# A change to a kernel

A Trainium2 kernel in Tile for eight cores. Each change is traced through the code before it is run; then its result is given, and at the end why.

## The inputs

From the reference program:

~~~python
D_MODEL = 1024
BATCH = 1
SEQ = 512
DEPTH = 2
N_MIXERS = 2
N_SSM_LAYERS = (DEPTH + 1) // 2
N_ATTN_LAYERS = DEPTH // 2
N_SUB = 3
D_FF = 2816
SSM_EXPAND = 2
D_INNER = SSM_EXPAND * D_MODEL
SSM_HEADDIM = 64
SSM_HEADS = D_INNER // SSM_HEADDIM
SSM_GROUPS = 4
SSM_STATE = 128
CONV_WIDTH = 3
CHUNK = 128
CONV_CH = D_INNER + 2 * SSM_GROUPS * SSM_STATE
SSM_IN = D_INNER + CONV_CH + 2 * SSM_HEADS
DA_HEADS = 8
DA_HEAD_DIM = 64
DA_V_DIM = 2 * DA_HEAD_DIM
DA_QK = DA_HEADS * 2 * DA_HEAD_DIM
DA_QKV = 2 * DA_QK + DA_HEADS * DA_V_DIM
Q_BLOCK = 128
ALPHA = (2 * DEPTH) ** 0.25
BETA = (8 * DEPTH) ** -0.25
LN_EPS = 1e-5
kernel_name = "hybrid_ssd_diffattn_macaron_deepnorm_adaln"
_drawn_inputs = setup_float32
def setup_float32(seed: int = 0) -> dict:
    key = jax.random.key(0)
    ks = jax.random.split(key, 24)
    f32 = jnp.float32
    nrm = lambda k, s, sc: jax.random.normal(k, s, f32) * sc
    NS, NA, H = N_SSM_LAYERS, N_ATTN_LAYERS, SSM_HEADS
    dt0 = jnp.exp(jax.random.uniform(ks[12], (NS, 2, H), f32) * (math.log(0.1) - math.log(0.001)) + math.log(0.001))
    return {
        "x": nrm(ks[0], (BATCH, SEQ, D_MODEL), 1.0),
        "c": nrm(ks[1], (BATCH, D_MODEL), 1.0),
        "ada_w": nrm(ks[2], (DEPTH, D_MODEL, N_SUB * 3 * D_MODEL), 0.1 * D_MODEL ** -0.5),
        "ada_b": nrm(ks[3], (DEPTH, N_SUB * 3 * D_MODEL), 0.01),
        "ln_g": 1.0 + nrm(ks[4], (DEPTH, N_SUB, D_MODEL), 0.01),
        "ln_b": nrm(ks[5], (DEPTH, N_SUB, D_MODEL), 0.01),
        "ffn_w_gate": nrm(ks[6], (DEPTH, 2, D_MODEL, D_FF), D_MODEL ** -0.5),
        "ffn_w_up": nrm(ks[7], (DEPTH, 2, D_MODEL, D_FF), D_MODEL ** -0.5),
        "ffn_w_down": nrm(ks[8], (DEPTH, 2, D_FF, D_MODEL), BETA * D_FF ** -0.5),
        "ssm_w_in": nrm(ks[9], (NS, D_MODEL, SSM_IN), D_MODEL ** -0.5),
        "ssm_conv_w": nrm(ks[10], (NS, CONV_WIDTH, CONV_CH), CONV_WIDTH ** -0.5),
        "ssm_conv_b": nrm(ks[11], (NS, CONV_CH), 0.01),
        "ssm_dt_bias": dt0 + jnp.log(-jnp.expm1(-dt0)),
        "ssm_a_log": jnp.log(jax.random.uniform(ks[13], (NS, 2, H), f32, 1.0, 16.0)),
        "ssm_d": 1.0 + nrm(ks[14], (NS, H), 0.01),
        "ssm_norm_g": 1.0 + nrm(ks[15], (NS, D_INNER), 0.01),
        "ssm_w_out": nrm(ks[16], (NS, D_INNER, D_MODEL), BETA * D_INNER ** -0.5),
        "attn_w_qkv": nrm(ks[17], (NA, D_MODEL, DA_QKV), D_MODEL ** -0.5),
        "attn_lambda": nrm(ks[18], (NA, 4, DA_HEAD_DIM), 0.1),
        "attn_subln_g": 1.0 + nrm(ks[19], (NA, DA_V_DIM), 0.01),
        "attn_w_out": nrm(ks[20], (NA, DA_HEADS * DA_V_DIM, D_MODEL), BETA * (DA_HEADS * DA_V_DIM) ** -0.5),
    }
def setup_float32(seed=0):
    import zlib
    import numpy as np
    out = dict(_drawn_inputs(seed))
    spreads = {}
    factors = {'ada_b': 4.031, 'ssm_conv_b': 8.0, 'ssm_d': 8.0, 'ssm_norm_g': 8.0, 'attn_subln_g': 8.0}
    for name, (base, spread) in spreads.items():
        noise = np.random.default_rng([zlib.crc32(name.encode()), seed]).standard_normal(out[name].shape)
        drawn = base * np.exp(spread * noise) if base else spread * noise
        out[name] = __import__('jax').numpy.asarray(drawn.astype(out[name].dtype))
    for name, factor in factors.items():
        out[name] = (out[name] * factor).astype(out[name].dtype)
    return out
def setup_inputs():
    return {k: jnp.asarray(v).astype(jnp.bfloat16) for k, v in setup_float32(0).items()}
~~~

## The kernel

This version passes the check below. Parts that the changes do not touch are left out, as marked.

~~~python
import math
import numpy as np
import ml_dtypes
from concourse import mybir
import concourse.bass as bass
BF = mybir.dt.bfloat16
F32 = mybir.dt.float32
ACT = mybir.ActivationFunctionType
ALU = mybir.AluOpType
AX = mybir.AxisListType
A8 = ("core_a", "core_b", "hbm")
GROUPS = [list(range(8))]
# ... lines 13 to 30 left out
def kernel(tc, ins, outs):
    nc = tc.nc
    from contextlib import ExitStack
# ... lines 34 to 37 left out
def weave(order, **gens):
    for name in order:
        next(gens[name], None)
    for g in gens.values():
        for _ in g:
            pass
class Kernel:
    def __init__(self, tc, nc, ins, outs, es):
        self.tc, self.nc, self.ins, self.outs = tc, nc, ins, outs
# ... lines 47 to 49 left out
        self.wk = es.enter_context(tc.sbuf_pool(name="wk", bufs=1))
        self.sm = es.enter_context(tc.sbuf_pool(name="sm", bufs=4))
        self.ps = es.enter_context(tc.psum_pool(name="ps", bufs=1))
    def psum(self, tag, shape, dt=F32):
        return self.ps.tile(shape, dt, name="ps_" + tag, tag=tag, bufs={"mm": 3, "y": 3}.get(tag, 1))
    def ld(self, out, in_):
        ins = self.nc.sync.dma_start(out=out, in_=in_)
        if self.gate_ins is not None:
# ... lines 58 to 60 left out
    def mark(self, ins):
        self.gate_ins = ins
    def next_loads(self, n):
        for _ in range(min(n, len(self.pend))):
            self.pend.pop(0)()
    def loads_first(self):
        nc, ins, wp, const, ld = self.nc, self.ins, self.wp, self.const, self.ld
# ... lines 68 to 97 left out
        ins, ld = self.ins, self.ld
# ... lines 99 to 107 left out
    def load_small(self, part):
        nc, ins, const, ld, pid = self.nc, self.ins, self.const, self.ld, self.pid
# ... lines 110 to 118 left out
        elif part == 1:
# ... lines 120 to 133 left out
    def load_attn_small(self):
        nc, ins, const, ld, pid = self.nc, self.ins, self.const, self.ld, self.pid
# ... lines 136 to 138 left out
        self.slope = const.tile([128, 1], F32, name="slope")
        ld(self.slope[:], stab[bass.ds(pid, 1), 0].partition_broadcast(128))
    def load_ssm(self):
        ins, wp, ld, pid = self.ins, self.wp, self.ld, self.pid
# ... lines 143 to 153 left out
            lambda: ld(self.wB[:], kp(wi[0, :, bass.ds(g2 * 128 + 4096, 128)])),
            lambda: ld(self.wC[:], kp(wi[0, :, bass.ds(g2 * 128 + 4608, 128)])),
            lambda: ld(self.wx[:], kp(wi[0, :, bass.ds(pid * 256 + 2048, 256)])),
            lambda: ld(self.wz[:], kp(wi[0, :, bass.ds(pid * 256, 256)])),
        ]
    def load_wso(self):
        self.ld(self.wso[:], self.ins["ssm_w_out"][0].rearrange("(k p) f -> p k f", p=128))
    def load_attn(self, part):
        wq, pid = self.ins["attn_w_qkv"], self.pid
        if part == 0:
            self.wqkv = [self.wp.tile([128, 8, 128], BF, name="wqkv%d" % j) for j in range(3)]
        if part < 3:
            self.ld(self.wqkv[part][:], wq[0, :, bass.ds(pid * 128 + 1024 * part, 128)].rearrange("(k p) f -> p k f", p=128))
        else:
            self.wao = self.wp.tile([128, 1024], BF, name="wao")
            self.ld(self.wao[:], self.ins["attn_w_out"][0])
    def consts(self):
        nc, const = self.nc, self.const
        self.ident = self.cst[:, 0:128]
        self.triF = self.cst[:, 128:256]
        self.triB = self.cst[:, 256:384]
        self.ones = const.tile([128, 128], BF, name="ones")
        nc.vector.memset(self.ones[:], 1.0)
        self.keep = const.tile([128, 512], BF, name="keep")
        nc.vector.memset(self.keep[:], 1.0)
        self.avg = const.tile([128, 128], BF, name="avg")
        nc.vector.memset(self.avg[:], 1.0 / 1024)
        self.chl = const.tile([128, 2], BF, name="chl")
        cf = const.tile([128, 1], F32, name="cf")
        nc.scalar.activation(cf[:], self.cT[:], ACT.Silu)
        nc.vector.tensor_copy(self.chl[:, 0:1], cf[:])
# ... lines 185 to 192 stand in the diff
        nc = self.nc
        n = (72, 72, 115)[r]
        p = self.psum("t", [128, 128], BF)
        nc.tensor.transpose(p[:, 0:n], self.rows[r][0:n, :], self.cst[0:n, 0:n])
        v = self.const.tile([128, n], F32, name="vec%d" % r)
        nc.vector.tensor_copy(v[:], p[:, 0:n])
        self.vec[r] = v
    def ada(self, l, b0, b1, step=100, tag="t"):
        nc = self.nc
        n = b1 - b0
        p = self.psum(tag, [128, 72, 2])
        for b in range(n):
            nc.tensor.matmul(p[:, b, :], self.aw[l][:, (b0 + b) * 128 : (b0 + b + 1) * 128], self.chl[:], start=True, stop=True)
            if b % step == step - 1 and b + 1 < n:
                yield
        part = self.const.tile([128, n], F32, name="part%d_%d" % (l, b0))
        self.last_part = nc.vector.tensor_reduce(out=part[:], in_=p[:, 0:n, :], axis=AX.X, op=ALU.add)
        allp = self.const.tile([128, 8, n], F32, name="allp%d_%d" % (l, b0))
        self.allgather(allp, part, "M")
        yield
        red = self.const.tile([128, n], F32, name="red%d_%d" % (l, b0))
        nc.vector.tensor_reduce(out=red[:], in_=allp[:].rearrange("p r b -> p b r"), axis=AX.X, op=ALU.add)
        nc.vector.tensor_tensor(out=self.mods[l][:, b0:b1], in0=red[:], in1=self.vec[l][:, b0:b1], op=ALU.add)
    def modvec(self, j, i):
        l, s = divmod(j, 3)
        return self.mods[l][:, (s * 3 + i) * 8 : (s * 3 + i + 1) * 8]
    def gate_vec(self, j):
        g = self.const.tile([128, 8], F32, name="gate%d" % j)
        f = 1.0 if j % 3 == 1 else 0.5
        self.nc.vector.tensor_scalar(out=g[:], in0=self.modvec(j, 2), scalar1=1.0, scalar2=f, op0=ALU.add, op1=ALU.mult)
        return g
    def ln_vecs(self, j):
# ... lines 225 to 234 left out
        nc.vector.tensor_scalar(out=m1[:], in0=self.modvec(j + 1, 1), scalar1=1.0, scalar2=None, op0=ALU.add)
        nc.vector.tensor_tensor(out=s[:], in0=g, in1=m1[:], op=ALU.mult)
        nc.vector.tensor_tensor(out=t[:], in0=b, in1=m1[:], op=ALU.mult)
        nc.vector.tensor_tensor(out=t[:], in0=t[:], in1=self.modvec(j + 1, 0), op=ALU.add)
# ... lines 239 to 251 left out
    def first_input(self):
        nc = self.nc
        self.warm(6)
        ada = self.ada(0, 0, 16)
        next(ada)
        self.mark(self.last_part)
# ... lines 258 to 268 left out
        u0 = self.early.tile([128, 8, 512], BF, name="u0")
        def flip(h, tag):
            banks = []
            for q in range(2):
                p = self.psum(tag, [128, 4, 256], BF)
# ... lines 274 to 276 left out
                banks.append(p)
            return banks
        def modulated(h, banks):
            for k in range(4):
                for q in range(2):
                    kk = 4 * q + k
                    o, i = u0[:, kk, h * 256 : (h + 1) * 256], banks[q][:, k, :]
                    if q and k:
                        nc.scalar.activation(o, i, ACT.Identity, bias=self.modvec(0, 0)[:, kk : kk + 1], scale=s[:, kk : kk + 1])
                    else:
                        nc.vector.tensor_scalar(out=o, in0=i, scalar1=s[:, kk : kk + 1], scalar2=self.modvec(0, 0)[:, kk : kk + 1], op0=ALU.mult, op1=ALU.add)
        self.row_vec(0)
        banks = flip(0, "mm")
        self.warm(4)
        for _ in ada:
            pass
        s = self.const.tile([128, 8], F32, name="s_in")
        nc.vector.tensor_scalar(out=s[:], in0=self.modvec(0, 1), scalar1=1.0, scalar2=None, op0=ALU.add)
        modulated(0, banks)
        def rest():
            modulated(1, flip(1, "y"))
            yield
            p = self.psum("t", [128, 8, 64], BF)
            for k in range(8):
                nc.tensor.transpose(p[:, k, :], xown[:, k * 128 : (k + 1) * 128], self.cst[0:64, 0:64])
            for h in range(2):
                xa = self.wk.tile([128, 8, 32], F32, name="xa%d" % h)
                nc.vector.tensor_scalar(out=xa[:], in0=p[:, :, 32 * h : 32 * h + 32], scalar1=ALPHA, scalar2=None, op0=ALU.mult)
                self.res[h] = xa
            yield
        self.res = [None, None]
        return [lambda k, h=h: u0[:, k, h * 256 : (h + 1) * 256] for h in range(2)], rest()
    def rsqrt_start(self, v, n):
        I32 = mybir.dt.int32
        y = self.sm.tile([128, n], F32, name="rs_y%d" % n)
        self.nc.vector.tensor_scalar(out=y[:].bitcast(I32), in0=v[:].bitcast(I32), scalar1=-0.5, scalar2=float(0x5F3759DF), op0=ALU.mult, op1=ALU.add)
        return y
    def rsqrt_steps(self, ys, count=1):
        nc = self.nc
        for _ in range(count):
            ts = [self.sm.tile([128, n], F32, name="rs_t%d" % n) for _, _, n in ys]
# ... lines 318 to 321 left out
            for t, (v, y, n) in zip(ts, ys):
                nc.vector.scalar_tensor_tensor(out=y[:], in0=t[:], scalar=1.5, in1=y[:], op0=ALU.add, op1=ALU.mult)
    def rsqrt(self, v, n):
        y = self.rsqrt_start(v, n)
        self.rsqrt_steps([(v, y, n)], 2)
        return y
# ... lines 328 to 331 left out
    def norm_half(self, j, h, vecs, peer=None):
        nc = self.nc
        rec = self.rec[h]
        z = self.psum("z", [128, 256])
# ... lines 336 to 338 left out
        zf = self.wk.tile([128, 8, 32], F32, name="zf%d" % h)
        nc.vector.tensor_tensor(out=flat(zf), in0=z[:], in1=flat(self.res[h]), op=ALU.add)
        zz = self.wk.tile([128, 2, 256], BF, name="zz%d" % h)
        nc.scalar.activation(zz[:, 1, :], flat(zf), ACT.Square)
        nc.vector.tensor_copy(zz[:, 0, :], flat(zf))
        yield
        st = self.psum("z", [128, 2, 32])
        for k in range(8):
            nc.tensor.matmul(st[:], self.avg[:], zz[:, :, k * 32 : (k + 1) * 32], start=k == 0, stop=k == 7)
        s, t, gA, bA = vecs()
        last = s is None
        bt = lambda v: v.unsqueeze(1).to_broadcast([128, 8, 32])
        bf = lambda v: v.unsqueeze(2).to_broadcast([128, 8, 32])
        mean = self.sm.tile([128, 32], F32, name="mean")
        nc.vector.tensor_copy(mean[:], st[:, 0, :])
        m2 = self.sm.tile([128, 32], F32, name="m2")
        nc.vector.tensor_tensor(out=m2[:], in0=mean[:], in1=mean[:], op=ALU.mult)
        xc = self.wk.tile([128, 8, 32], F32, name="xc%d" % h)
        nc.vector.tensor_tensor(out=xc[:], in0=zf[:], in1=bt(mean[:]), op=ALU.subtract)
        var = self.sm.tile([128, 32], F32, name="var")
        nc.vector.scalar_tensor_tensor(out=var[:], in0=st[:, 1, :], scalar=EPS, in1=m2[:], op0=ALU.add, op1=ALU.subtract)
        y = self.rsqrt_start(var, 32)
        ys = [(var, y, 32)]
        if peer is not None:
            q = peer[0]()
            yq = self.rsqrt_start(q, 2)
            ys.append((q, yq, 2))
        um = self.wk.tile([128, 8, 32], F32, name="um%d" % h)
        nc.vector.tensor_tensor(out=um[:], in0=xc[:], in1=bf(gA if last else s[:]), op=ALU.mult)
        self.rsqrt_steps(ys)
        yield
        self.rsqrt_steps(ys)
        if peer is not None:
            peer[1](yq)
        yield
        nc.vector.tensor_tensor(out=um[:], in0=um[:], in1=bt(y[:]), op=ALU.mult)
        if not last:
            u = self.ex.tile([128, 256], BF, name="u%d" % h)
            nc.vector.tensor_tensor(out=u[:].rearrange("p (a b) -> p a b", a=8), in0=um[:], in1=bf(t[:]), op=ALU.add)
            xa = self.wk.tile([128, 8, 32], F32, name="xa%d" % h)
            uT = self.ex.tile([128, 8, 256], BF, name="uT%d" % h)
# ... lines 380 to 389 stand in the diff
            yield
            return
        xb = self.wk.tile([128, 8, 32], BF, name="xb%d" % h)
        nc.vector.tensor_tensor(out=xb[:], in0=um[:], in1=bf(bA), op=ALU.add)
        yield
        p = self.psum("t", [32, 8, 128], BF)
        for k in range(8):
            nc.tensor.transpose(p[:, k, :], xb[:, k, :], self.ident)
        xo = self.wk.tile([32, 1024], BF, name="xout%d" % h)
        nc.vector.tensor_copy(xo[:], p[:].rearrange("p a b -> p (a b)"))
        xg = self.wp.tile([32, 8, 1024], BF, name="xg%d" % h, tag="aw")
        self.allgather(xg, xo, "AB"[h])
        nc.sync.dma_start(out=self.outs[0][0, h * 256 : (h + 1) * 256, :].rearrange("(r t) d -> t r d", t=32), in_=xg[:])
# ... lines 403 to 424 stand in the diff
                                            in1=g[:, 2 * fp : 2 * fp + 2].unsqueeze(2).unsqueeze(3).to_broadcast([128, 2, 8, 32]), op=ALU.mult)
                if fp == 3 and loads:
                    self.mark(i)
            else:
                for e in range(2):
                    fb = fp * 2 + e
                    nc.scalar.activation(src[:, :, fb * 32 : (fb + 1) * 32], p[:, e, :].rearrange("p (s t) -> p s t", t=32), ACT.Copy, scale=g[:, fb : fb + 1])
            if fp == 3:
                self.send(h, src)
                self.next_loads(loads)
            yield
    def ffn_half(self, j, h, gate):
        nc = self.nc
        l, s = divmod(j, 3)
        wg, wu, wd = self.W[l, s // 2]
        hT = self.wk.tile([128, 3, 256], BF, name="hT%d" % h)
        u = self.u[h]
        N = (128, 128, 96)
        p = {}
        def mms(hb, e):
            n = N[hb]
            if e == 0:
                p[hb] = self.psum("mm", [128, 2, 256])
            w = (wg, wu)[e]
            for k in range(8):
                nc.tensor.matmul(p[hb][:n, e, :], w[:, k, hb * 128 : hb * 128 + n], u(k), start=k == 0, stop=k == 7)
        def act(hb):
            n = N[hb]
            sg = self.wk.tile([128, 256], F32, name="sg", bufs=3)
            nc.scalar.activation(sg[:n], p[hb][:n, 0, :], ACT.Silu)
            nc.vector.tensor_tensor(out=hT[:n, hb, :], in0=sg[:n], in1=p[hb][:n, 1, :], op=ALU.mult)
        if (j, h) == (0, 0):
            for hb in range(3):
                mms(hb, 0)
                yield
            for hb in range(3):
                mms(hb, 1)
                act(hb)
                yield
        else:
            for hb in range(3):
                mms(hb, 0)
                yield
                mms(hb, 1)
                if hb:
                    yield
# ... lines 471 to 477 stand in the diff
        pl = nc.gpsimd
        self.cdiag = const.tile([128, 4, 3, 128], BF, name="cdiag")
        for i in range(4):
            for j in range(3):
                col = 98 + 2 * j + i if i < 2 else (104 + j if i == 2 else 107 + j)
                nc.scalar.activation(self.cdiag[:, i, j, :], self.ident, ACT.Copy, scale=V[:, col : col + 1])
        dcol = const.tile([128, 2], F32, name="dcol")
        for b in range(2):
            for e in range(2):
                pl.tensor_copy(dcol[64 * e : 64 * e + 64, b : b + 1], self.dsk[64 * e : 64 * e + 64, 2 * b + e : 2 * b + e + 1])
        self.ddiag = const.tile([128, 2, 128], BF, name="ddiag")
        for b in range(2):
            nc.scalar.activation(self.ddiag[:, b, :], self.ident, ACT.Copy, scale=dcol[:, b : b + 1])
        self.id8 = const.tile([8, 8], F32, name="id8")
        pl.tensor_copy(self.id8[:], self.cst[0:8, 0:8])
        self.dtbf = const.tile([128, 8], F32, name="dtbf")
        pl.tensor_copy(self.dtbf[:], self.dtb[:])
        self.wdo = const.tile([128, 8, 2, 4], BF, name="wdo")
        nc.gpsimd.tensor_copy(self.wdo[:], self.wdt[:].rearrange("p k (d h) -> p k d h", d=2)[:, :, :, bass.ds(self.pid * 4, 4)])
    def ssm_alloc(self):
        nc, mx = self.nc, self.mx
        self.S = S = {}
        S["raw"] = mx.tile([128, 4, 514], BF, name="raw")
        S["zs"] = mx.tile([128, 2, 512], BF, name="zs")
        S["xc"] = mx.tile([128, 4, 512], BF, name="xc")
        S["yz"] = mx.tile([128, 2, 512], F32, name="yz")
        S["sq"] = mx.tile([128, 2, 512], BF, name="sq")
        S["yn"] = mx.tile([128, 2, 512], BF, name="yn")
        S["Bt"] = mx.tile([128, 4, 128], BF, name="Bt")
        for n in ("dt", "ncs", "wdec", "dtot"):
            S[n] = [mx.tile([128, 2, 8], F32, name="%s%d" % (n, h)) for h in range(2)]
        for n in ("ah", "al"):
            S[n] = [mx.tile([128, 2, 8], BF, name="%s%d" % (n, h)) for h in range(2)]
# ... lines 511 to 516 left out
        for n in ("E", "ec", "xt", "xw", "H", "W", "M", "wv"):
# ... lines 518 to 521 left out
    def ssm_dt(self, h):
        nc = self.nc
        u = self.u[h]
        pd = self.psum("mm", [8, 256])
        for k in range(8):
            nc.tensor.matmul(pd[:], self.wdo[:, k, :, :].rearrange("p d h -> p (d h)"), u(k), start=k == 0, stop=k == 7)
        dsb = self.mwk.tile([8, 256], F32, name="dsb")
        self.S["dsb", h] = dsb
        return nc.vector.tensor_copy(dsb[:], pd[:])
    def ssm_softplus(self, h, between=lambda: None):
        nc, S = self.nc, self.S
        dsb = S["dsb", h]
        pt = self.psum("t", [128, 2, 8])
        for cc in range(2):
            nc.tensor.transpose(pt[:, cc, :], dsb[:, cc * 128 : (cc + 1) * 128], self.id8[:])
        f32t = lambda n: self.mwk.tile([128, 2, 8], F32, name=n)
# ... lines 538 to 540 left out
        nc.vector.tensor_tensor(out=dtr[:], in0=pt[:], in1=bc8(self.dtbf[:]), op=ALU.add)
        nc.vector.scalar_tensor_tensor(out=ab[:], in0=dtr[:], scalar=-1.0, in1=dtr[:], op0=ALU.mult, op1=ALU.max)
        nc.scalar.activation(ab[:], ab[:], ACT.Exp, scale=-1.0)
        nc.scalar.activation(ab[:], ab[:], ACT.Ln, bias=1.0)
        between()
        nc.vector.scalar_tensor_tensor(out=dt[:], in0=dtr[:], scalar=0.0, in1=ab[:], op0=ALU.max, op1=ALU.add)
# ... lines 547 to 549 left out
    def ssm_cumsum(self, h):
        nc, S = self.nc, self.S
        dt, ah, al = S["dt"][h], S["ah"][h], S["al"][h]
        cs = self.psum("t", [128, 2, 2, 8])
# ... lines 554 to 562 left out
        nc.vector.tensor_tensor(out=wdec[:], in0=cs[:, 1], in1=ncs[:], op=ALU.add)
# ... lines 564 to 568 left out
    def ssm_masks(self, h, c2s=(0, 1)):
        nc, S = self.nc, self.S
        tri = (self.triF, self.triB)
        for c2 in c2s:
            m = [self.mwk.tile([128, 4, 128], BF, name="M%d" % d) if d else self.mx.tile([128, 4, 128], BF, name="M%d_%d" % (h, c2)) for d in range(2)]
            for d in range(2):
                i = nc.gpsimd.tensor_tensor(out=m[d][:], in0=tri[d].unsqueeze(1).to_broadcast([128, 4, 128]),
                                        in1=S["dt"][h][:, c2, 4 * d : 4 * d + 4].unsqueeze(2).to_broadcast([128, 4, 128]), op=ALU.mult)
            nc.gpsimd.tensor_tensor(out=m[0][:], in0=m[0][:], in1=m[1][:], op=ALU.add)
            S["M"][2 * h + c2] = m[0]
            if (h, c2) == (0, 0):
                self.mark(i)
                self.next_loads(7)
    def ssm_xbc(self, h, i, p):
        self.nc.scalar.copy(self.S["raw"][:, i : i + 2, 1 + h * 256 : 257 + h * 256], p[:])
    def ssm_conv(self, h):
        nc, S = self.nc, self.S
        V = self.vec[2]
        lo, hi = ((0, 255), (255, 512))[h]
        for i in (2, 3, 0, 1):
            p = self.psum("mm", [128, 257])
            for jj in range(3):
                nc.tensor.matmul(p[:, 0 : hi - lo], self.cdiag[:, i, jj, :], S["raw"][:, i, lo + jj : hi + jj], start=jj == 0, stop=jj == 2)
            nc.scalar.activation(S["xc"][:, i, lo:hi], p[:, 0 : hi - lo], ACT.Silu, bias=V[:, 110 + i : 111 + i])
    def ssm_z_mm(self, h):
        pz = self.psum("mm", [128, 2, 256])
# ... lines 595 to 601 left out
    def ssm_decay(self, cc, tag="mm"):
        nc, S = self.nc, self.S
        h, c2 = divmod(cc, 2)
        tri = (self.triF, self.triB)
        bc = []
        for d in range(2):
            p = self.psum(tag, [128, 4, 128])
            for hh in range(4):
                for n, v in enumerate((S["ah"][h], S["al"][h])):
                    nc.tensor.matmul(p[:, hh, :], v[:, c2, 4 * d + hh : 4 * d + hh + 1].to_broadcast([128, 128]), tri[d], start=n == 0, stop=n == 1)
            bc.append(p)
        S["bc", cc] = bc
    def ssm_t0(self, cc):
        S = self.S
        h, c2 = divmod(cc, 2)
        S[cc, "t1"] = t1 = self.mwk.tile([128, 4, 128], F32, name="t1")
        for hh in range(4):
            self.nc.scalar.activation(t1[:, hh, :], S["bc", cc][0][:, hh, :], ACT.Identity, bias=S["ncs"][h][:, c2, hh : hh + 1])
    def ssm_t1(self, cc):
        nc, S = self.nc, self.S
        h, c2 = divmod(cc, 2)
        bc, ncs = S["bc", cc], S["ncs"][h]
        if (cc, "t1") not in S:
            self.ssm_t0(cc)
        t1 = S[cc, "t1"]
        for hh in range(4):
            nc.vector.scalar_tensor_tensor(out=t1[:, hh, :], in0=bc[1][:, hh, :], scalar=ncs[:, c2, 4 + hh : 5 + hh], in1=t1[:, hh, :], op0=ALU.add, op1=ALU.min)
        S["t1", cc] = t1
    def ssm_exp(self, cc, parts=("ec", "E"), ds=(0, 1)):
        nc, S = self.nc, self.S
        if "ec" in parts:
            for d in ds:
                if (d, cc) in ((0, 0), (1, 3)):
                    continue
                ec = self.mx.tile([128, 4, 128], BF, name="ec%d_%d" % (d, cc))
                nc.scalar.activation(ec[:], S["bc", cc][d][:], ACT.Exp)
                S["ec"][d, cc] = ec
        if "E" in parts:
            E = self.mx.tile([128, 4, 128], BF, name="E%d" % cc)
            nc.scalar.activation(E[:], S["t1", cc][:], ACT.Exp)
            S["E"][cc] = E
    def ssm_em(self, cc):
        self.nc.vector.tensor_tensor(out=self.S["E"][cc][:], in0=self.S["E"][cc][:], in1=self.S["M"][cc][:], op=ALU.mult)
    def ssm_tokens(self, cc):
        nc, S = self.nc, self.S
        sl = slice(cc * 128, (cc + 1) * 128)
        p = self.psum("mm", [128, 384], BF)
        for i in (2, 0, 1):
            nc.tensor.transpose(p[:, i * 128 : (i + 1) * 128], S["xc"][:, i, sl], self.ident)
        S["xt"][cc] = xt = self.mx.tile([128, 3, 128], BF, name="xt%d" % cc)
        nc.scalar.copy(xt[:].rearrange("p a b -> p (a b)"), p[:])
    def ssm_wdecs(self):
        nc, S = self.nc, self.S
# ... lines 655 to 659 left out
        for d, cc, to in ((1, 3, 1), (1, 2, 0), (1, 3, 0), (0, 0, 2), (0, 1, 3), (0, 0, 3)):
            v = self.mx.tile([128, 4], F32, name="wv%d%d%d" % (d, cc, to))
            step = 1 if d == 0 else -1
            nc.gpsimd.tensor_tensor(out=v[:], in0=wv[d, cc, to - step], in1=(f if d == 0 else b)("dtot", to - step), op=ALU.mult)
            wv[d, cc, to] = v[:]
    def ssm_xw(self, d, cc, to, eng):
        S = self.S
        S["xw"][d, cc, to] = xw = self.mwk.tile([128, 4, 64], BF, name="xw%d%d%d" % (d, cc, to), bufs=1)
        eng.tensor_tensor(out=xw[:], in0=S["xt"][cc][:, 0:2, :].rearrange("p a (e d) -> p (a e) d", e=2),
                          in1=S["wv"][d, cc, to].unsqueeze(2).to_broadcast([128, 4, 64]), op=ALU.mult)
    def ssm_states(self, *targets):
        nc, S = self.nc, self.S
        n = len(targets)
        p = self.psum("z", [128, n, 256])
        for i, (d, to) in enumerate(targets):
# ... lines 675 to 677 left out
        hb = self.mx.tile([128, n, 256], BF, name="Hb%d%d" % targets[0])
# ... lines 679 to 681 left out
    def ssm_cb(self, cc):
        nc, S = self.nc, self.S
        sl = slice(cc * 128, (cc + 1) * 128)
        pcb = self.psum("t", [128, 128])
        nc.tensor.matmul(pcb[:], S["xc"][:, 2, sl], S["xc"][:, 3, sl], start=True, stop=True)
        S["cb", cc] = cb = self.mwk.tile([128, 128], BF, name="cb")
        nc.scalar.copy(cb[:], pcb[:])
    def ssm_w(self, cc):
        S = self.S
        S["W"][cc] = S["E"][cc]
        self.nc.vector.tensor_tensor(out=S["W"][cc][:], in0=S["E"][cc][:], in1=S["cb", cc][:].unsqueeze(1).to_broadcast([128, 4, 128]), op=ALU.mult)
    def ssm_ec(self, d, cc, eng):
        S = self.S
        ec = S["ec"][d, cc]
        eng.tensor_tensor(out=ec[:], in0=ec[:], in1=S["xc"][:, 3, cc * 128 : (cc + 1) * 128].unsqueeze(1).to_broadcast([128, 4, 128]), op=ALU.mult)
    def ssm_y(self, cc):
        nc, S = self.nc, self.S
        sl = slice(cc * 128, (cc + 1) * 128)
        y = self.psum("y", [128, 2, 128])
        for b in range(2):
            nc.tensor.matmul(y[:, b, :], self.ddiag[:, b, :], S["xc"][:, b, sl], start=b == 0, stop=False, skip_group_check=True)
# ... lines 703 to 710 left out
        nc.scalar.activation(S["sq"][:, :, sl], S["yz"][:, :, sl], ACT.Square)
    def ssm_ssq(self, h):
        nc, S = self.nc, self.S
        pq = self.psum("z", [128, 2])
        for c2 in range(2):
            cc = 2 * h + c2
            for b in range(2):
                nc.tensor.matmul(pq[:, c2 : c2 + 1], S["sq"][:, b, cc * 128 : (cc + 1) * 128], self.ones[:, 0:1], start=b == 0, stop=b == 1)
        ssq = self.mx.tile([128, 2], F32, name="ssq%d" % h)
        self.last = nc.vector.tensor_copy(ssq[:], pq[:])
        allq = self.mx.tile([128, 8, 2], F32, name="allq%d" % h)
        self.allgather(allq, ssq, "M")
        S["allq", h] = allq
    def ssm_rms_start(self, h):
        nc, S = self.nc, self.S
        allq = S["allq", h]
        q = self.mx.tile([128, 2], F32, name="q%d" % h)
        g0 = (self.pid // 2) * 2
        nc.vector.tensor_reduce(out=q[:], in_=allq[:, bass.ds(g0, 2), :].rearrange("p r c -> p c r"), axis=AX.X, op=ALU.add)
        nc.vector.tensor_scalar(out=q[:], in0=q[:], scalar1=1.0 / 512, scalar2=EPS, op0=ALU.mult, op1=ALU.add)
        return q
    def ssm_rms_rows(self, h, rq):
        nc, S = self.nc, self.S
        rh = self.mx.tile([128, 2], BF, name="rh%d" % h)
        rl = self.mx.tile([128, 2], BF, name="rl%d" % h)
        nc.vector.tensor_copy(rh[:], rq[:])
        nc.vector.tensor_tensor(out=rl[:], in0=rq[:], in1=rh[:], op=ALU.subtract)
        S["rb", h] = rb = self.psum("mm", [128, 2, 128])
        for c2 in range(2):
            for n, v in enumerate((rh, rl)):
                nc.tensor.matmul(rb[:, c2, :], v[:, c2 : c2 + 1].to_broadcast([128, 128]), self.ident, start=n == 0, stop=n == 1)
    def ssm_yn(self, h):
        nc, S = self.nc, self.S
# ... lines 744 to 748 left out
    def ssm_out(self, h, gate, dve):
        hs = slice(h * 256, (h + 1) * 256)
        mats = [(lambda fb, b=b: self.wso[:, b, fb * 128 : (fb + 1) * 128], self.S["yn"][:, b, hs]) for b in range(2)]
        for _ in self.project_out(h, mats, gate, dve):
            pass
    def ssm(self):
        nc, S = self.nc, self.S
# ... lines 756 to 758 left out
        yield
        p = self.psum("mm", [128, 2, 256])
        self.ssm_proj(0, self.wB, 0, p[:, 0, :])
        self.ssm_softplus(0)
        yield
        self.ssm_proj(0, self.wC, 0, p[:, 1, :])
        self.ssm_xbc(0, 2, p)
        yield
        p = self.psum("mm", [128, 2, 256])
        self.ssm_proj(0, self.wx, 0, p[:, 0, :])
        self.ssm_cumsum(0)
        yield
        self.ssm_proj(0, self.wx, 1, p[:, 1, :])
        self.ssm_xbc(0, 0, p)
        yield
        nc.scalar.preload_act_table_set(SILU)
        self.ssm_conv(0)
        yield
# ... lines 777 to 781 left out
        yield
# ... lines 783 to 785 left out
        yield
# ... lines 787 to 793 left out
        p = self.psum("mm", [128, 2, 256])
# ... lines 795 to 800 left out
        p = self.psum("mm", [128, 2, 256])
# ... lines 802 to 828 left out
        yield
        for d, cc, to in ((1, 3, 2), (0, 0, 2), (0, 1, 3), (0, 2, 3)):
# ... lines 831 to 843 left out
        self.ssm_rms_rows(0, self.rsqrt(self.ssm_rms_start(0), 2))
        self.ssm_t1(2)
        self.ssm_yn(0)
        self.ssm_exp(2, ("E",))
        self.ssm_exp(3, ("ec",))
        self.ssm_states((0, 3))
        self.ssm_cb(2)
        self.ssm_t1(3)
        self.ssm_cb(3)
        yield
        self.ssm_exp(3, ("E",))
        for d, cc in ((0, 2), (1, 2), (0, 3)):
            self.ssm_ec(d, cc, G if d == 0 else V)
        self.ssm_em(2)
        self.ssm_w(2)
        self.ssm_em(3)
        self.ssm_w(3)
        self.ssm_y(2)
        yield
        self.ssm_y(3)
        self.ssm_ssq(1)
        yield
    def attn_setup(self):
        nc, const, wk = self.nc, self.const, self.wk
        lp = const.tile([128, 2, 64], F32, name="lp")
        lv = self.lamt[:].rearrange("p (a b) d -> p a b d", b=2)
        nc.vector.tensor_tensor(out=lp[:], in0=lv[:, :, 0, :], in1=lv[:, :, 1, :], op=ALU.mult)
        ls = const.tile([128, 2], F32, name="ls")
        nc.vector.tensor_reduce(out=ls[:], in_=lp[:], axis=AX.X, op=ALU.add)
        nc.scalar.activation(ls[:], ls[:], ACT.Exp)
        yield
        self.nlam = const.tile([128, 1], F32, name="nlam")
        nc.vector.tensor_scalar(out=self.nlam[:], in0=ls[:, 0:1], scalar1=LAM_INIT, scalar2=-1.0, op0=ALU.add, op1=ALU.mult)
# ... lines 877 to 884 stand in the diff
        nc, S = self.nc, self.S
        u = self.u[h]
        hs = slice(h * 256, (h + 1) * 256)
        p = self.psum("mm", [128, 2, 256])
        for e in range(2):
            for k in range(8):
                nc.tensor.matmul(p[:, e, :], self.wqkv[e][:, k, :], u(k), start=k == 0, stop=k == 7)
            if e:
                nc.scalar.copy(S["qk"][:, :, hs], p[:])
            yield
        pv = self.psum("mm", [128, 256])
        for k in range(8):
            nc.tensor.matmul(pv[:], self.wqkv[2][:, k, :], u(k), start=k == 0, stop=k == 7)
        vs = self.mwk.tile([128, 256], BF, name="vs")
        nc.vector.tensor_copy(vs[:], pv[:])
        yield
        p = self.psum("t", [128, 2, 128], BF)
        for cc in range(2):
            nc.tensor.transpose(p[:, cc, :], vs[:, cc * 128 : (cc + 1) * 128], self.ident)
        nc.vector.tensor_copy(S["vt"][:, 2 * h : 2 * h + 2, :], p[:])
        yield
    def attn_mm(self, i, m):
        qk = self.S["qk"]
        self.S["sc", i, m] = sc = self.psum("mm", [128, 512])
        self.nc.tensor.matmul(sc[:], qk[64 * m : 64 * m + 64, 0, i * 128 : (i + 1) * 128], qk[64 * m : 64 * m + 64, 1, :], start=True, stop=True)
    def attn_soft(self, i, m):
# ... lines 911 to 934 stand in the diff
        pt = self.psum("t", [128, 4, 128], BF)
        for jj in range(4):
            nc.tensor.transpose(pt[:, jj, :], w[:, jj * 128 : (jj + 1) * 128], self.ident)
        S["wT", i] = wT = wk.tile([128, 4, 128], BF, name="wT")
        nc.scalar.copy(wT[:], pt[:])
    def attn_o(self, i):
        nc, S = self.nc, self.S
        h, c2 = divmod(i, 2)
        if c2 == 0:
            S["o", h] = self.psum("y" if h else "z", [128, 2, 128])
            S["q", h] = self.mx.tile([128, 2], F32, name="q%d" % h)
        o = S["o", h]
# ... lines 947 to 994 stand in the diff
        self.uT, self.u, self.rec = [None, None], [None, None], [None, None]
        early = tc.sbuf_pool(name="early", bufs=1)
        self.early = early.__enter__()
        self.loads_first()
        self.consts()
        self.u, second = self.first_input()
        V = {}
        gates = {}
        def gate(j):
            def get():
                if j not in gates:
                    gates[j] = self.gate_vec(j)
                return gates[j]
            return get
        def vecs(j):
            def get():
                if j not in V:
                    V[j] = self.ln_vecs(j)
                return V[j]
            return get
        P = self.pend
        P += [lambda: self.load_aw(0, 6144, 9216), self.load_wso]
        P += [lambda p=p: self.load_ffn(0, 1, p) for p in range(3)]
        P += [lambda a=a: self.load_aw(1, a, a + 2304) for a in range(0, 9216, 2304)]
        P += [lambda p=p: self.load_ffn(1, 0, p) for p in range(3)]
        P += [lambda p=p: self.load_attn(p) for p in range(4)]
        P += [lambda p=p: self.load_ffn(1, 1, p) for p in range(3)]
        def ada_mid():
            ada = self.ada(0, 16, 24)
            next(ada)
            self.mark(self.last_part)
            self.load_aw(0, 3072, 6144)
            self.load_small(2)
            self.load_ssm()
            self.load_attn_small()
            yield
            yield from ada
            yield
        def ada_ssm():
            self.row_vec(2)
            ada = self.ada(0, 24, 48)
            next(ada)
            self.mark(self.last_part)
            self.next_loads(4)
            yield
            next(ada, None)
            self.ssm_setup()
            yield
        weave("fffxfafxfaf", f=self.ffn_half(0, 0, gate(0)), a=ada_mid(), x=second)
        weave("faffnfanfffnfn", f=self.ffn_half(0, 1, gate(0)), a=ada_ssm(), n=self.norm_half(0, 0, vecs(0)))
        early.__exit__(None, None, None)
        lam = self.attn_setup()
        with tc.sbuf_pool(name="mx1", bufs=1) as self.mx, tc.sbuf_pool(name="mwk1", bufs=2) as self.mwk:
            self.ssm_alloc()
            next(lam)
            ssm = self.ssm()
            nB, ada = self.norm_half(0, 1, vecs(0)), self.ada(0, 48, 72)
            for g in "sssnsnsnsnasnss":
                next({"s": ssm, "n": nB, "a": ada}[g], None)
            next(ada, None)
            self.row_vec(1)
            vecs(1)()
# ... lines 1057 to 1062 stand in the diff
            next(nA)
# ... lines 1064 to 1069 stand in the diff
            self.ssm_out(1, gate(1), (1, 3))
        self.nc.scalar.preload_act_table_set("silu_and_others")
        next(nA, None)
        weave("ffafbfbfbfbaf", f=self.ffn_half(2, 0, gate(2)), a=ada, b=nB)
        for _ in lam:
            pass
        self.ffn_b(2, gate, vecs)
        self.ffn_a(2, 3, gate, vecs)
        self.ffn_b(3, gate, vecs)
        with tc.sbuf_pool(name="mx4", bufs=1) as self.mx, tc.sbuf_pool(name="mwk4", bufs=2) as self.mwk:
# ... lines 1080 to 1091 stand in the diff
            yield from self.norm_half(j, h, vecs(j))
    def ffn_a(self, i, j, gate, vecs):
        weave("fffnfnfffnfn", f=self.ffn_half(j, 0, gate(j)), n=self.norm_half(i, 1, vecs(i)))
    def ffn_b(self, j, gate, vecs):
        weave("fffnfnfffnfn", f=self.ffn_half(j, 1, gate(j)), n=self.norm_half(j, 0, vecs(j)))
~~~

## The check

Each version is built for the chip and then run in the instruction-level simulator with its race detector on. The run must end, and the outputs must be finite and agree with the reference within bounds. A version can fail by a data race, a semaphore race, a deadlock, NaN or inf, wrong values, a read of memory that it has not written, or a refusal by the build. The simulator fills memory that was never written with NaN and refuses most reads of bytes that still belong to an earlier tile. Tile gives a tile its slot at its first write; tiles of one tag take their slots in the order in which the code first writes them, while other ready work may be reordered; a deadlock over slots is found when the kernel is built.

## Change 1, to the kernel above

~~~diff
--- before.py
+++ after.py
@@ -185,8 +185,8 @@
         nc.vector.tensor_tensor(out=self.chl[:, 1:2], in0=cf[:], in1=self.chl[:, 0:1], op=ALU.subtract)
         self.vec = [None, None, None]
         self.mods = [const.tile([128, 72], F32, name="mods%d" % l) for l in range(2)]
-    def warm(self, n):
-        p = self.psum("t", [128, 512])
+    def warm(self, n, tag="t"):
+        p = self.psum(tag, [128, 512])
         for _ in range(n):
             self.nc.tensor.matmul(p[:], self.ones[:], self.keep[:], start=True, stop=True)
     def row_vec(self, r):
@@ -380,10 +380,7 @@
             self.allgather(uT, u, "AB"[h])
             self.uT[h] = uT
             self.u[h] = lambda k: uT[:, :, k * 32 : (k + 1) * 32]
-            i = nc.gpsimd.tensor_tensor(out=xa[:], in0=xc[:], in1=bt(y[:]), op=ALU.mult)
-            if (j, h) == (2, 0):
-                self.mark(i)
-                self.next_loads(1)
+            nc.gpsimd.tensor_tensor(out=xa[:], in0=xc[:], in1=bt(y[:]), op=ALU.mult)
             nc.gpsimd.tensor_tensor(out=xa[:], in0=xa[:], in1=bf(gA[:]), op=ALU.mult)
             nc.gpsimd.tensor_tensor(out=xa[:], in0=xa[:], in1=bf(bA[:]), op=ALU.add)
             self.res[h] = xa
@@ -403,22 +400,22 @@
     def project_out(self, h, mats, gate, dve=(1, 3), loads=0):
         nc = self.nc
         src = self.ex.tile([128, 8, 256], BF, name="src%d" % h)
-        banks = [self.psum("y", [128, 2, 256]) for _ in range(3)]
         M = len(mats)
+        banks = [self.psum("mm" if M == 3 and fp == 3 else "y", [128, 2, 256]) for fp in range(4 if M == 3 else 3)]
         def mms(p, fp, ns):
             for e in range(2):
                 for n in ns:
                     lt, r = mats[n]
                     nc.tensor.matmul(p[:, e, :], lt(fp * 2 + e), r, start=e == 0 and n == 0, stop=n == M - 1, skip_group_check=True)
         if M == 3:
-            for fp in range(3):
+            for fp in range(4):
                 mms(banks[fp], fp, (0, 1))
         g = gate()
         for fp in range(4):
-            if fp == 3:
+            if fp == len(banks):
                 banks.append(self.psum("y", [128, 2, 256]))
             p = banks[fp]
-            mms(p, fp, (2,) if M == 3 and fp < 3 else range(M))
+            mms(p, fp, (2,) if M == 3 else range(M))
             if fp in dve:
                 o = src[:, :, fp * 64 : fp * 64 + 64].rearrange("p s (e t) -> p e s t", e=2)
                 i = nc.vector.tensor_tensor(out=o, in0=p[:].rearrange("p e (s t) -> p e s t", t=32),
@@ -471,7 +468,7 @@
                 act(hb)
                 yield
         mats = [(lambda fb, hb=hb: wd[: N[hb], hb, fb * 128 : (fb + 1) * 128], hT[: N[hb], hb, :]) for hb in range(3)]
-        yield from self.project_out(h, mats, gate, loads={(0, 1): 2, (2, 0): 2, (2, 1): 2, (3, 0): 2, (3, 1): 3}.get((j, h), 0))
+        yield from self.project_out(h, mats, gate, loads={(0, 1): 2, (2, 0): 3, (2, 1): 2, (3, 0): 2, (3, 1): 3}.get((j, h), 0))
     def ssm_setup(self):
         nc, const = self.nc, self.const
         V = self.vec[2]
@@ -877,8 +874,8 @@
         nc.vector.tensor_tensor(out=self.nlam[:], in0=self.nlam[:], in1=ls[:, 1:2], op=ALU.add)
         self.dist = const.tile([128, 896], F32, name="dist")
         nc.gpsimd.iota(self.dist[:], pattern=[[-1, 896]], base=384, channel_multiplier=1, allow_small_or_imprecise_dtypes=True)
-        nc.vector.scalar_tensor_tensor(out=self.dist[:], in0=self.dist[:], scalar=-1.0, in1=self.dist[:], op0=ALU.mult, op1=ALU.max)
-        nc.vector.tensor_scalar(out=self.dist[:], in0=self.dist[:], scalar1=self.slope[:, 0:1], scalar2=None, op0=ALU.mult)
+        nc.scalar.activation(self.dist[:], self.dist[:], ACT.Abs)
+        nc.scalar.activation(self.dist[:], self.dist[:], ACT.Copy, scale=self.slope[:, 0:1])
         self.subg = const.tile([128, 1], F32, name="subg")
         nc.vector.tensor_scalar(out=self.subg[:], in0=self.vec[2][:, 114:115], scalar1=1.0 - LAM_INIT, scalar2=None, op0=ALU.mult)
     def attn_proj(self, h):
@@ -911,24 +908,25 @@
         nc, S, wk = self.nc, self.S, self.mwk
         if m == 0:
             S["sums", i] = self.sm.tile([128, 2], F32, name="sums")
+            if i % 2 == 0:
+                S["rs", i // 2] = self.mx.tile([128, 2, 2], F32, name="rs%d" % (i // 2))
         s = wk.tile([128, 512], F32, name="s%d" % m)
         mx = self.sm.tile([128, 1], F32, name="mx%d" % m)
         nc.vector.tensor_tensor_reduce(out=s[:], in0=S["sc", i, m][:], in1=self.dist[:, 384 - 128 * i : 896 - 128 * i], scale=-0.125, scalar=3.0e38,
                                        op0=ALU.add, op1=ALU.min, accum_out=mx[:])
         S["pm", i, m] = pm = wk.tile([128, 512], BF, name="pm%d" % m)
         nc.scalar.activation(pm[:], s[:], ACT.Exp, bias=mx[:], scale=-1.0, accum_out=S["sums", i][:, m : m + 1])
-    def attn_r(self, i):
-        nc, S, wk = self.nc, self.S, self.mwk
-        S["rs", i] = rs = self.sm.tile([128, 2], F32, name="rs")
-        nc.vector.reciprocal(rs[:], S["sums", i][:])
-        nc.vector.tensor_scalar(out=rs[:, 1:2], in0=rs[:, 1:2], scalar1=self.nlam[:, 0:1], scalar2=None, op0=ALU.mult)
-        S["at1", i] = t1 = wk.tile([128, 512], BF, name="at1")
-        nc.vector.tensor_scalar(out=t1[:], in0=S["pm", i, 1][:], scalar1=rs[:, 1:2], scalar2=None, op0=ALU.mult)
     def attn_w(self, i):
         nc, S, wk = self.nc, self.S, self.mwk
-        rs, t1 = S["rs", i], S["at1", i]
+        h, c2 = divmod(i, 2)
+        rs = S["rs", h][:, c2, :]
+        nc.vector.reciprocal(rs, S["sums", i][:])
+        c = self.sm.tile([128, 1], F32, name="c")
+        nc.vector.scalar_tensor_tensor(out=c[:], in0=rs[:, 1:2], scalar=self.nlam[:, 0:1], in1=S["sums", i][:, 0:1], op0=ALU.mult, op1=ALU.mult)
+        yield
         S["w", i] = w = wk.tile([128, 512], BF, name="aw_")
-        nc.vector.scalar_tensor_tensor(out=w[:], in0=S["pm", i, 0][:], scalar=rs[:, 0:1], in1=t1[:], op0=ALU.mult, op1=ALU.add)
+        nc.vector.scalar_tensor_tensor(out=w[:], in0=S["pm", i, 1][:], scalar=c[:, 0:1], in1=S["pm", i, 0][:], op0=ALU.mult, op1=ALU.add)
+        yield
     def attn_T(self, i):
         nc, S, wk = self.nc, self.S, self.mwk
         w = S["w", i]
@@ -947,48 +945,62 @@
         for jj in range(4):
             nc.tensor.matmul(o[:, c2, :], S["wT", i][:, jj, :], S["vt"][:, jj, :], start=jj == 0, stop=jj == 3)
         ob = self.mwk.tile([128, 128], F32, name="ob")
-        nc.scalar.activation(ob[:], o[:, c2, :], ACT.Square, accum_out=S["q", h][:, c2 : c2 + 1])
+        nc.scalar.activation(ob[:], o[:, c2, :], ACT.Square, scale=S["rs", h][:, c2, 0:1], accum_out=S["q", h][:, c2 : c2 + 1])
     def attn_norm(self, h):
         nc, S = self.nc, self.S
         q, o = S["q", h], S["o", h]
         nc.vector.tensor_scalar(out=q[:], in0=q[:], scalar1=1.0 / 128, scalar2=EPS, op0=ALU.mult, op1=ALU.add)
-        r = self.rsqrt(q, 2)
+        yield
+        r = self.rsqrt_start(q, 2)
+        yield
+        t = self.sm.tile([128, 2], F32, name="rs_t2")
+        for _ in range(2):
+            nc.vector.tensor_tensor(out=t[:], in0=r[:], in1=r[:], op=ALU.mult)
+            yield
+            nc.vector.scalar_tensor_tensor(out=t[:], in0=t[:], scalar=-0.5, in1=q[:], op0=ALU.mult, op1=ALU.mult)
+            yield
+            nc.vector.scalar_tensor_tensor(out=r[:], in0=t[:], scalar=1.5, in1=r[:], op0=ALU.add, op1=ALU.mult)
+            yield
+        nc.vector.tensor_tensor(out=r[:], in0=r[:], in1=S["rs", h][:, :, 0], op=ALU.mult)
+        yield
         on = self.mwk.tile([128, 2, 128], BF, name="on")
         nc.vector.tensor_tensor(out=on[:], in0=o[:], in1=r[:].unsqueeze(2).to_broadcast([128, 2, 128]), op=ALU.mult)
         po = self.psum("z", [128, 2, 128], BF)
         for c2 in range(2):
             nc.tensor.transpose(po[:, c2, :], on[:, c2, :], self.ident)
         nc.scalar.activation(S["oT"][:, h * 256 : (h + 1) * 256], po[:].rearrange("p a b -> p (a b)"), ACT.Copy, scale=self.subg[:, 0:1])
+        yield
     def attn_out(self, h, gate):
         S = self.S
-        for _ in self.project_out(h, [(lambda fb: self.wao[:, fb * 128 : (fb + 1) * 128], S["oT"][:, h * 256 : (h + 1) * 256])], gate):
+        for _ in self.project_out(h, [(lambda fb: self.wao[:, fb * 128 : (fb + 1) * 128], S["oT"][:, h * 256 : (h + 1) * 256])], gate, () if h else (1, 3)):
             pass
     def attn_rest(self, gate, nA):
-        order = """m00 m01 m10 s00 s01 m11 s10 m20 s11 r0 w0 m21 t0 s20 r1 s21 w1 m30 o0 t1 m31 s30 r2 w2 t2 s31 o1 r3 n0
-                   w3 u0 o2 t3 o3 A A n1 u1 A A A"""
+        order = """m00 m01 m10 s00 s01 m11 k s10 w0 w0 m20 k s11 t0 m21 k s20 w1 w1 o0 s21 m30 t1 k m31 s30 o1 n0 w2 n0 w2 n0 n0 t2 s31
+                   n0 n0 w3 n0 n0 o2 w3 n0 n0 u0 t3 o3 K n1 n1 n1 n1 n1 n1 n1 n1 n1 n1 A A u1 A A A"""
+        step = {}
         for op in order.split():
             a = [int(c) for c in op[1:]]
             if op[0] == "m":
                 self.attn_mm(*a)
             elif op[0] == "s":
                 self.attn_soft(*a)
-            elif op[0] == "r":
-                self.attn_r(*a)
-            elif op[0] == "w":
-                self.attn_w(*a)
             elif op[0] == "t":
                 self.attn_T(*a)
             elif op[0] == "o":
                 self.attn_o(*a)
-            elif op[0] == "n":
-                self.attn_norm(*a)
+            elif op[0] == "k":
+                self.warm(1, "y")
+            elif op[0] == "K":
+                self.warm(4, "mm")
+            elif op[0] in "wn":
+                if op not in step:
+                    step[op] = (self.attn_w if op[0] == "w" else self.attn_norm)(*a)
+                next(step[op])
             elif op[0] == "u":
                 self.attn_out(a[0], gate)
                 if a[0]:
                     self.nc.scalar.preload_act_table_set("silu_and_others")
             else:
-                if nA is None or not hasattr(nA, "__next__"):
-                    nA = nA()
                 next(nA, None)
     def build(self):
         tc = self.tc
@@ -1057,6 +1069,7 @@
             gate(1)()
             next(ssm)
             self.ssm_out(0, gate(1), (1, 3))
+            self.warm(4)
             next(ssm)
             peer = (lambda: self.ssm_rms_start(1), lambda y: self.ssm_rms_rows(1, y))
             nA, nB, ada = self.norm_half(1, 0, vecs(1), peer), self.norm_half(1, 1, vecs(1)), self.ada(1, 0, 72, 36)
@@ -1064,6 +1077,7 @@
             next(ssm)
             next(nA)
             next(ada)
+            self.warm(8, "y")
             next(nA)
             next(nA)
             self.ssm_yn(1)
@@ -1080,12 +1094,21 @@
             self.S = {"qk": self.mx.tile([128, 2, 512], BF, name="qk"), "vt": self.mx.tile([128, 4, 128], BF, name="vt"), "oT": self.mx.tile([128, 512], BF, name="oT")}
             self.nc.scalar.preload_act_table_set("natural_log_exp_and_others")
             weave("ppnpnnn", p=self.attn_proj(0), n=self.norm_half(3, 1, vecs(3)))
+            vecs(4)()
+            gate(4)()
+            self.warm(18)
             for _ in self.attn_proj(1):
                 pass
-            self.attn_rest(gate(4), lambda: self.norm_half(4, 0, vecs(4)))
+            self.attn_rest(gate(4), self.norm_half(4, 0, vecs(4)))
         weave("ffbfbfbfb", f=self.ffn_half(5, 0, gate(5)), b=self.norm_half(4, 1, vecs(4)))
         self.ffn_b(5, gate, vecs)
-        for _ in self.norm_half(5, 1, vecs(5)):
+        last = self.norm_half(5, 1, vecs(5))
+        self.warm(10, "mm")
+        next(last)
+        self.warm(3, "mm")
+        next(last)
+        self.warm(16, "mm")
+        for _ in last:
             pass
     def after_mixer(self, j, vecs):
         for h in range(2):
~~~

### Trace

1. The hunks, in order.
 - `warm` takes a tag.
 - `norm_half` drops the mark and `next_loads(1)` at (2,0).
 - `project_out` gets a fourth early bank, tag "mm", for M == 3.
 - The load count of (2,0) goes from 2 to 3.
 - `dist` gets its absolute value and slope on ScalarE.
 - `attn_soft` allocates `rs0`/`rs1` [128,2,2] in `mx`; `attn_r` goes; `attn_w` becomes a generator with a [128,1] tile `c`.
 - `attn_o` squares with a scale; `attn_norm` becomes a generator; the second `attn_out` passes `dve=()`.
 - `attn_rest` has a new order string with warm ops.
 - `build` gains warms, early `vecs(4)()` and `gate(4)()`, and a hand-stepped last norm.

2. Loads. `P` holds 2+3+4+3+4+3 = 19 entries. The printed pops are 4 (ada_ssm), which take the four loads that `load_ssm` puts in front, 2 (0,1) and 7 (masks), which leaves entry 9 next. Before: (2,0) popped 9 and 10, and the norm popped 11, the `load_ffn(1, 0, 2)` load. Now (2,0) pops 9, 10 and 11. The norm's pop came at its fourth step, when f had made 8 calls in "fffnfnfffnfn"; (2,1) yields 2+3+3 = 8 times before `project_out`, so its pops of 12 and 13 still follow. The order of loads is the same, and `load_ffn(1, 0, 2)` is only earlier. `self.mark(i)` is reached because 3 is in (1, 3).

3. `project_out`, M == 3. The list gives y, y, y, mm, each [128,2,256] fp32 = 2 KiB, one bank. Banks in total: mm 3 + y 3 + t 1 + z 1 = 8. `if fp == len(banks)` compares 3 with 4, so nothing is appended; for M of 1 or 2 the list has 3 entries and the fourth is appended at fp 3.

4. Can the fourth "mm" tile wait for ever? p[0], p[1] and p[2] hold the three slots. The new one needs p[0] back, whose last reader is the multiply in `act(0)`, fed only by earlier matmuls. The two "mm" banks of `flip(0, "mm")` are read by `modulated(0, banks)` before. The fp 3 bank then waits for `g`. For (0,0), string "fffxfafxfaf": the second `a` finishes the ada that writes mods 16 to 24 before the last `f` opens `project_out`. No cycle.

5. Accumulation. In bank 3: e=0,n=0 has start=True and clears the bank's bits; e=0,n=1 adds; e=1,n=0 finds clear bits and overwrites; e=1,n=1 adds; later n=2 adds in both halves with stop. The Trainium skill's PSUM page states exactly this overwrite-where-clear rule. Each fp has its own bank, so no start clears another's bits.

6. `dist`. iota on GpSimd, then `ACT.Abs` in place, then Copy with `scale=self.slope[:, 0:1]`, an fp32 [128,1] operand as `project_out` already gives. The result is slope·|d|. Is abs in the active table? The Trainium skill's page on activation LUTs lists abs among the fillers in every set.

7. Algebra of `attn_w`. Old: pm0/s0 + pm1·nlam/s1. New: c = (1/s1)·nlam·s0 and w = pm1·c + pm0, which is s0 times the old. Then o is s0 times too large per query, and queries lie on o's partitions, because wT is the stationary operand. Square with `scale=S["rs", h][:, c2, 0:1]` gives the sum of (o/s0)²; r is multiplied by `S["rs", h][:, :, 0]`, shape [128,2], before `on`. The old result is restored. The Newton steps repeat t=r², t·(-0.5)·q, (t+1.5)·r twice; the last matches the printed tail of `rsqrt_steps`, whose first lines are left out.

8. Steps per generator. `attn_w` has two yields: w0 w0, w1 w1, w2 n0 w2, and w3 … w3 are two calls each, and each t comes after the second. `attn_norm` yields 1 + 1 + 6 + 1 + 1 = 10. n0 calls: 1, 2 around w2, 3 and 4 before t2, 5 and 6 after s31, 7 and 8 after w3, 9 and 10 before u0: ten. n1: ten between K and A. No StopIteration, and oT is written before u0 and u1.

9. First writes. `rs0` is allocated at s00; w0 writes its c2=0 and w1 its c2=1; o0 reads only c2=0; n0's ninth step reads both, after w1. q0's columns come from o0 and o1, and the first n0 follows o1. For h=1: w2, w3, o2, o3, then n1. Everything read has been written.

10. SBUF slots. pm0 has 2: i=2 at s20 needs i=0 freed by w0's second step, earlier in the string; i=3 at s30 needs w1, earlier. pm1 likewise: s21 after w0, s31 after w1. `sums` has 4 slots and 4 tiles. `rs_t2` and `c` have 4 each. `at1` is gone, so the pool shrinks.

11. PSUM "mm" in attention. m00, m01, m10 fill it; m11 needs s00 (before it), m20 needs s01, m21 needs s10, m30 needs s11, m31 needs s20: all earlier. K follows s31.

12. "y" in attention. The four `k` tiles are written and never read, so their slots return when their matmul ends. Now o2 precedes u0 and keeps one slot until n1's tenth step. Does u0 starve? It uses two slots in turn: fp2 needs fp0 read, which needs only `g`, written by `gate(4)()`. u0 finishes without n1. In "z", o for h=0 is read by `on` before `po` takes the slot; nA starts after n1.

13. The warms in `build`. `self.warm(8, "y")` stands where `ada(1, 0, 72, 36)` holds the only "t" bank across its yield, and tag "y" avoids a self-wait there. `self.warm(4)` on "t" precedes that ada's creation, and the printed t users finish within their own method. `warm(18)` follows a drained weave. The last warms use "mm", free once ffn (5,1) is drained. Some ssm lines are left out; none printed holds "y" at that point.

14. The end of `attn_rest`. `nA` is now the generator itself; it has four yields and gets five A calls, and `next(nA, None)` takes the end. `rec[0]` exists after u0's send. In u1 with `dve=()`, `i` is never read. Of the mods, `vecs(4)` needs only those of layer 1, complete since ffn (2,0).

15. Weighing. No fault was found. The riskiest new access is o2's "y" bank, held across u0's four banks; it closes because each bank of u0 is read with `g` alone. Next is the fp 3 bank in "mm", closed by `act(0)`'s read. The scaling by s0 cancels through `rs`. The forecast is a pass.

Verdict before the run: it passes the check (chance of passing: 87 in 100).

### Result

The version passed the check.

## Why change 1 passed

A near version deadlocked:

~~~text
concourse.bass_interp.DeadlockException: Deadlock detected!
Tile ps_t_1548 (needed by I-1549, InstMatmult from kernel.py::191) is waiting for a slot of tag 't' of pool 'ps' (bufs=1); all of that tag's slots are held by ps_t_1511.
If the tiles on a line above must be live at the same time, raise bufs= for their tag or give some of them another tag.
Core 0, ins I-1550, InstMatmult from kernel.py::191 deadlocked waiting for instruction I-1549, InstMatmult from kernel.py::191 to start in instruction I-1550
Core 0, ins I-1551, InstMatmult from kernel.py::191 deadlocked waiting for instruction I-1550, InstMatmult from kernel.py::191 to start in instruction I-1551
[cut]
~~~

From that version to this one:

~~~diff
--- before.py
+++ after.py
@@ -1078,5 +1078,5 @@
             next(nA)
             next(ada)
-            self.warm(8)
+            self.warm(8, "y")
             next(nA)
             next(nA)
~~~

The easiest place to break is the eight-matmul warm-up beside the adaLN product of the second layer. `self.ada(1, 0, 72, 36)` writes matmuls 0 to 35 into `p = self.psum(tag, [128, 72, 2])` under its default tag "t". It then yields, with matmuls 36 to 71 and the `tensor_reduce` that last reads `p` still to come. By `{"mm": 3, "y": 3}.get(tag, 1)`, "t" has one slot, so `p` keeps it across the yield.

The near version put `self.warm(8)` right after that `next(ada)`, on the default tag "t". Its message says so: `ps_t_1548`, needed by the matmul I-1549, waits for "t" (bufs=1), and the slot is held by `ps_t_1511`, which is ada's `p`. The message names no line for that tile, but `next(ada)` stands directly before the warm-up, and the 36 numbers between 1511 and 1548 match ada's matmuls 0 to 35. The release comes only from work that the code writes after the warm-up, at the next `a` in `weave("ffafbfbfbfbaf", ...)`, and the kernel's `tc.manual_schedule` makes PE issue its matmuls in the order written, so nothing can free it. I-1550 and I-1551 queue behind I-1549.

`self.warm(8, "y")` takes one of three slots of another tag, whose printed users have finished by then. The rule comes from the code and the message: a tile holds its slot until its last access, so under `tc.manual_schedule` a tile of a one-slot tag must not be first written while another tile holds that slot and its release still needs work written later on the same engine. Nothing was run on a chip.

The trace in hindsight. The forecast was right. Step 13 decided it: ada "holds the only "t" bank across its yield", and tag "y" avoids the self-wait. The near run confirms that reason. Step 15 ranked o2's "y" bank as riskiest instead; the pass settles that doubt, and the fp 3 bank in "mm" too. Recounted: 19 pending loads in `P` and the four that `load_ssm` puts in front, 13 of them popped before (2,0), eight PSUM banks, ten `n0` and ten `n1` calls, five `A` calls against four yields. Step 13's claim on the other "y" and "t" users rests partly on left-out ssm lines, and step 14's `rec[0]` on the left-out `send`.

To carry over. When a filler matmul is inserted between two steps of a generator, check whether that generator still holds a PSUM tile of the filler's tag and whether the tag has a spare slot. If the release needs work written later on the same engine, that engine issues in the order written (`tc.manual_schedule`) and the tag has one slot, the build deadlocks.
